# A change to a kernel

A Trainium2 kernel in raw Bass. Each change is traced through the code before it is run; then its result is given, and at the end why.

## The inputs

From the reference program:

~~~python
D_MODEL = 1024
BATCH = 1
SEQ = 256
DEPTH = 2
DEC_BATCH = 1
DEC_SEQ = 64
PAST_LEN = 512
CHUNK = 64
POOL_WINDOWS = (2, 4, 8, 16)
N_POOL_GROUPS = len(POOL_WINDOWS)
POOL_GW = D_MODEL // N_POOL_GROUPS
POOL_BUF = max(POOL_WINDOWS) - 1
WINDOW = 128
N_BACK = WINDOW // CHUNK
HEAD_DIM = 64
N_HEADS = D_MODEL // HEAD_DIM
N_KV_HEADS = 4
GROUP = N_HEADS // N_KV_HEADS
D_FF = 7 * D_MODEL // 2
N_EXPERTS = 8
TOP_K = 2
PLE_DIM = 256
EPS = 1e-6
N_A = DEPTH // 2
N_B = DEPTH - N_A
N_DENSE = (DEPTH + 1) // 2
N_MOE = DEPTH // 2
NEG = -1e30
kernel_name = 'yoco_pool_swa_sink_stream_step'
_drawn_inputs = setup_inputs
def setup_inputs(seed: int = 0) -> dict:
    key = jax.random.key(seed)
    ks = iter(jax.random.split(key, 40))
    f32 = jnp.float32
    def nrm(shape, scale=1.0):
        return jax.random.normal(next(ks), shape, f32) * scale
    kv_buf = _kv_buf_len()
    kvw = N_KV_HEADS * HEAD_DIM
    qw = N_HEADS * HEAD_DIM
    return {
        'x_prompt': nrm((BATCH, SEQ, D_MODEL)),
        'x_sample': nrm((DEC_BATCH, DEC_SEQ, D_MODEL)),
        'state_pool': nrm((N_A, DEC_BATCH, POOL_BUF, D_MODEL)),
        'cache_k': nrm((DEC_BATCH, kv_buf, N_KV_HEADS, HEAD_DIM)),
        'cache_v': nrm((DEC_BATCH, kv_buf, N_KV_HEADS, HEAD_DIM)),
        'p_prompt': nrm((DEPTH, BATCH, SEQ, PLE_DIM)),
        'p_sample': nrm((DEPTH, DEC_BATCH, DEC_SEQ, PLE_DIM)),
        'g_mix': 1.0 + nrm((DEPTH, D_MODEL), 0.05),
        'g_ffn': 1.0 + nrm((DEPTH, D_MODEL), 0.05),
        'g_ple': 1.0 + nrm((DEPTH, D_MODEL), 0.05),
        'g_kv': 1.0 + nrm((D_MODEL,), 0.05),
        'g_final': 1.0 + nrm((D_MODEL,), 0.05),
        'w_pool': nrm((N_A, N_POOL_GROUPS, POOL_GW, POOL_GW), POOL_GW ** -0.5),
        'pool_scale': 1.0 + nrm((N_A, D_MODEL), 0.1),
        'w_q': nrm((N_B, D_MODEL, qw), D_MODEL ** -0.5),
        'b_q': nrm((N_B, qw), 0.02),
        'w_k': nrm((D_MODEL, kvw), D_MODEL ** -0.5),
        'b_k': nrm((kvw,), 0.02),
        'w_v': nrm((D_MODEL, kvw), D_MODEL ** -0.5),
        'b_v': nrm((kvw,), 0.02),
        'w_o': nrm((N_B, qw, D_MODEL), qw ** -0.5),
        'sinks': nrm((N_B, N_HEADS), 0.5),
        'w1_dense': nrm((N_DENSE, D_MODEL, D_FF), D_MODEL ** -0.5),
        'w3_dense': nrm((N_DENSE, D_MODEL, D_FF), D_MODEL ** -0.5),
        'w2_dense': nrm((N_DENSE, D_FF, D_MODEL), D_FF ** -0.5),
        'w_router': nrm((N_MOE, D_MODEL, N_EXPERTS), D_MODEL ** -0.5),
        'b_router': nrm((N_MOE, N_EXPERTS), 0.01),
        'w1_moe': nrm((N_MOE, N_EXPERTS, D_MODEL, D_FF), D_MODEL ** -0.5),
        'w3_moe': nrm((N_MOE, N_EXPERTS, D_MODEL, D_FF), D_MODEL ** -0.5),
        'w2_moe': nrm((N_MOE, N_EXPERTS, D_FF, D_MODEL), D_FF ** -0.5),
        'w_ple_proj': nrm((DEPTH, PLE_DIM, D_MODEL), PLE_DIM ** -0.5),
        'w_ple_gate': nrm((DEPTH, D_MODEL, D_MODEL), D_MODEL ** -0.5),
    }
def setup_inputs(seed=0):
    import zlib
    import numpy as np
    out = dict(_drawn_inputs(seed))
    spreads = {}
    factors = {'g_ple': 2.957, 'b_q': 8.0, 'b_k': 3.053, 'sinks': 34.518, 'b_router': 4.858, 'b_v': 2.674}
    for name, (base, spread) in spreads.items():
        noise = np.random.default_rng([zlib.crc32(name.encode()), seed]).standard_normal(out[name].shape)
        drawn = base * np.exp(spread * noise) if base else spread * noise
        out[name] = __import__('jax').numpy.asarray(drawn.astype(out[name].dtype))
    for name, factor in factors.items():
        out[name] = (out[name] * factor).astype(out[name].dtype)
    return out
~~~

## The kernel

This version passes the check below. Parts that the changes do not touch are left out, as marked.

~~~python
import concourse.bass as bass
from concourse import mybir
from contextlib import ExitStack
F32 = mybir.dt.float32
F32R = mybir.dt.float32r
BF16 = mybir.dt.bfloat16
I32 = mybir.dt.int32
U32 = mybir.dt.uint32
ALU = mybir.AluOpType
ACT = mybir.ActivationFunctionType
AX = mybir.AxisListType
P = 128
D, TP, TS = 1024, 256, 64
T = TP + TS
KC = D // P
FF = 3584
FC = FF // P
NE = 8
HIST = 15
WINDOWS = (2, 4, 8, 16)
BAND = P + HIST
PLE = 256
NEG = -1e30
EPS = 1e-6
G_MIX0, G_FFN0, G_PLE0, G_KV, G_MIX1, G_FFN1, G_PLE1, G_FIN, POOL_SC, B_Q, B_K, B_V = range(12)
NVEC = 12
UNIT, NRAW, NSPL = 2048, 6, 3
Q_POOL = 0
Q_UP = 1
NUP = FF // 256
Q_DOWN = Q_UP + 2 * NUP
Q_PROJ = Q_DOWN + NUP
Q_GATE = Q_PROJ + 1
Q_K, Q_V = Q_GATE + 4, Q_GATE + 5
Q_Q = Q_V + 1
Q_O = Q_Q + 4
Q_EMB = Q_O + 4
Q_MOE = Q_EMB + 1
NBK = 7
SEQ = [("g", 0), ("u", 0)]
# ... lines 41 to 43 left out
NU = 2 * len(SEQ)
POS = {s: 2 * n for n, s in enumerate(SEQ)}
QBANK = (4, 6, 4, 6)
PVBANK = (7, 4)
ORDS = ((4, 5, 6, 7, 0, 1, 2, 3), (0, 1, 2, 3, 4, 5, 6, 7))
EBANK = (4, 5, 6, 0, 2, 3, 7, 5)
STATB = {1: 7, 2: 7, 3: 7, 4: 7, 5: 7, 6: 7}
assert POS["d", 0] == KC
NSLOT = NU // 2 + 3
NBACK = NU - 20
assert NU % NRAW == 0 and NU % NSPL == 0 and NRAW % NSPL == 0
RND = NU // NRAW
def build(nc, A):
    ctx = ExitStack()
    with ctx:
        def sb(name, shape, dt=F32):
            return ctx.enter_context(nc.sbuf_tensor("s_" + name, shape, dt))
        def sem(name):
            return ctx.enter_context(nc.semaphore(name))
        PS = ctx.enter_context(nc.psum_tensor("PS", [P, 8, 512], F32))
        raw = sb("raw", [P, NRAW, UNIT])
        Sh, Sl = sb("Sh", [P, NSPL, UNIT], F32R), sb("Sl", [P, NSPL, UNIT], F32R)
        NA = 12 * T
        Ah, Al = sb("Ah", [P, NA], F32R), sb("Al", [P, NA], F32R)
        G = sb("G", [P, FC * T])
        xT = sb("xT", [P, KC, T])
        hT = sb("hT", [P, KC, T])
# ... lines 71 to 83 left out
        wr = sb("wr", [P, KC, NE])
        br = sb("br", [P, NE])
        lgT = sb("lgT", [NE, T])
# ... lines 87 to 105 left out
        PT = sb("PT", [P, T], F32R)
# ... lines 107 to 109 left out
        y_dram = nc.dram_tensor("y_dram", (T + P, D), F32, kind="Internal").ap()
        rows_dram = nc.dram_tensor("rows_dram", (T, D), F32, kind="Internal").ap()
        cnt = sb("cnt", [1, 4])
        extra = sb("extra", [1, 1], I32)
        def view(t, a, n, k=None):
            v = t[:, a:a + n]
            return v if k is None else v.rearrange("p (k n) -> p k n", k=k)
        sq3 = view(sq, 0, KC * T, KC)
        Ah3, Al3 = view(Ah, 0, KC * T, KC), view(Al, 0, KC * T, KC)
        PA = (KC * T, 3072)
# ... lines 120 to 126 left out
        def operand(a, s, c):
            return view(a, KC * T + T * c, T) if s == 3 and c < 3 else view(a, T * c, T)
        guT = view(G, 0, FC * T, FC)
        GUOFF = [2 * T * n for n in (5, 0, 1, 2, 5, 0, 2, 5)]
        sig, gtm, ep3s = view(G, 0, 2 * T, 2), view(G, 2 * T, 2 * T, 2), (view(G, 4 * T, KC * T, KC), sq3)
        xw, yrows = view(G, 4 * T, KC * T, KC), view(G, 12 * T, 3 * D, 3)
        def squared(k):
            return sq3 if k < 5 else hT
        NKEY = TP + 128 + TS
# ... lines 136 to 163 left out
        sq_ready, stat_done, std_ready, x_ready = sem("sq_ready"), sem("stat_done"), sem("std_ready"), sem("x_ready")
        sum_ready, sgr_ready, gm_ready, gsc_ready, kvs_ready, qs_ready = (sem(n) for n in ("sum_ready", "sgr_ready", "gm_ready", "gsc_ready", "kvs_ready", "qs_ready"))
        h_ready, hh_ready, hl_ready = sem("h_ready"), sem("hh_ready"), sem("hl_ready")
# ... lines 167 to 173 left out
        lgT_done, lgT_ready = sem("lgT_done"), sem("lgT_ready")
# ... lines 175 to 190 left out
        def _(sp):
            def load(q, src, r=0):
                if q >= NRAW:
                    sp.wait_ge(lo_ready, r * NRAW + (q - NRAW + 1))
                if not isinstance(r, int):
                    sp.sem_inc(slots_freed, 1)
                sp.dma_start(raw[:, q % NRAW, :], src).then_inc(raw_loaded[q % NRAW], 16)
            def trunk(q):
                load(q, A["w_trunk"][q])
            def trunk_at(q, r):
                load(q, A["w_trunk"][bass.ds(r * NRAW + q, 1)].rearrange("a p n -> p (a n)"), r)
            def expert(e, n, r=0):
                load(Q_MOE + n, A["w_moe"][bass.ds(e * NU + n, 1)].rearrange("a p n -> p (a n)"), r)
# ... lines 204 to 217 left out
            sp.dma_start(sinks[:, :], A["sinks"]).then_inc(small_loaded, 16)
            sp.dma_start(wr[:, :, :], A["w_router"].rearrange("(k p) n -> p k n", p=P)).then_inc(small_loaded, 16)
            sp.dma_start(pT[:, :].rearrange("p (k t) -> p k t", k=2), A["pT"][0].rearrange("(k p) t -> p k t", p=P)).then_inc(p_loaded, 16)
            with sp.Fori(0, 3) as i:
# ... lines 222 to 244 left out
            for half in range(2):
                for t in range(3):
                    r = TS if t == 2 else P
                    o = 512 * half
                    sp.wait_ge(hrow_ready, 3 * half + t + 1)
                    sp.dma_start(rows_dram[P * t:P * t + r, o:o + 512], hrow[0:r, t, o:o + 512]).then_inc(rows_stored, 16)
            sp.wait_ge(xrow_loaded, 16)
# ... lines 252 to 276 left out
        NCONST = 13
# ... lines 278 to 284 left out
            def step(ins):
                steps[0] += 1
                ins.then_inc(built, 1)
                pool.wait_ge(built, steps[0])
# ... lines 289 to 332 left out
            def gather_rows(count):
                pool.wait_ge(ix_ready, count)
                pool.sem_inc(fetch_begun, 1)
                pool.indirect_dma_start(xrow, None, rows_dram, bass.IndirectOffsetOnAxis(ix[:, 0:1], 0)).then_inc(xrow_loaded, 16)
# ... lines 337 to 358 left out
        def _(act):
# ... lines 360 to 363 left out
            def hi(q, r=0):
                act.wait_ge(raw_loaded[q % NRAW], r * 16 + 16 * (q // NRAW + 1))
                if q >= NSPL:
                    act.wait_ge(unit_done, r * NRAW + (q - NSPL + 1))
                for o in (0, UNIT // 2):
                    nc.scalar.activation(Sh[:, q % NSPL, o:o + UNIT // 2], raw[:, q % NRAW, o:o + UNIT // 2], ACT.Copy).then_inc(hi_ready, 1)
            tables = [0]
            def table(f):
                tables[0] += 1
                nc.scalar.activation(spare[:, tables[0]:tables[0] + 1], eps[:, :], f)
            def squares(k, c0, c1):
                for c in range(c0, c1):
                    act.wait_ge(x_ready, KC * (k - 1) + c + 1)
                    nc.scalar.activation(squared(k)[:, c, :], xT[:, c, :], ACT.Square).then_inc(sq_ready, 1)
            def root(k):
                act.wait_ge(stat_done, k + 1)
                nc.scalar.activation(std[:, :], PS[:, STATB[k], 0:T], ACT.Sqrt, bias=eps[:, :], scale=1.0 / D).then_inc(std_ready, 1)
            def root_columns(k):
                act.wait_ge(stat_done, k + 1)
                nc.scalar.activation(stdc[:, 0:2], PS[:, STATB[k], 0:2], ACT.Sqrt, bias=eps[:, :], scale=1.0 / D)
                nc.scalar.activation(stdc[0:TS, 2:3], PS[0:TS, STATB[k], 2:3], ACT.Sqrt, bias=eps[0:TS, :], scale=1.0 / D).then_inc(std_ready, 1)
            def weighted(g, k, c0, c1):
                out = hT if k == 4 else xw
                for c in range(c0, c1):
                    act.wait_ge(x_ready, KC * (k - 1) + c + 1)
                    nc.scalar.activation(out[:, c, :], xT[:, c, :], ACT.Copy, scale=vec[:, g, c:c + 1]).then_inc(h_ready, 1)
            def high_g(s, g, k, c0=0, c1=KC):
                for c in range(c0, c1):
                    act.wait_ge(x_ready, KC * (k - 1) + (c | (k == 1)) + 1)
                    nc.scalar.activation(operand(Ah, s, c), xT[:, c, :], ACT.Copy, scale=vec[:, g, c:c + 1]).then_inc(hh_ready, 1)
            act.wait_ge(consts, 2)
            table(ACT.Sqrt)
            for t in range(3):
                r = TS if t == 2 else P
# ... lines 398 to 402 left out
            for c in range(KC):
                act.wait_ge(band_done, c + 1)
                nc.scalar.activation(Ah3[:, c, :], PS[:, c, 0:T], ACT.Copy).then_inc(hh_ready, 1)
            hi(1)
            hi(2)
# ... lines 408 to 412 left out
            def silu(r, b):
                act.wait_ge(gm_ready, r * 3 + (b + 1))
                act.wait_ge(gu_ready, r * 6 + (2 * b + 2))
                nc.scalar.activation(sg, gmt, ACT.Silu).then_inc(silu_done, 2)
            def high_gu(d, src):
                o = GUOFF[d]
                nc.scalar.activation(view(Ah, o, 2 * T), src, ACT.Copy).then_inc(gh_ready, 1)
            def six_units(i, j0=0):
                for j in range(j0, 6):
                    if j % 2 == 0:
                        silu(i, j // 2)
                    hi(Q_UP + j + NSPL, i)
# ... lines 425 to 444 left out
            hi(Q_PROJ + 1)
            table(ACT.Sqrt)
            act.wait_ge(p_loaded, 16)
            nc.scalar.activation(view(Ah, PA[0], 2 * T), pT[:, :], ACT.Copy).then_inc(ph_ready, 1)
            def embedding(layer, q, n):
                if n < KC - 1:
                    act.wait_ge(part_done, 7 * (15 + layer) + n + 1)
                else:
                    act.wait_ge(unit_done, q + 1)
                c = ORDS[layer][n]
                nc.scalar.activation(ep3s[layer][:, c, :], PS[:, EBANK[n] if layer else c, 0:T], ACT.Copy).then_inc(eple_ready, 1)
            def gate_phase(layer, k, s, g, q, r, ahead):
                for c in range(KC):
# ... lines 458 to 462 left out
                squares(k, 0, KC)
                table(ACT.Sqrt)
                if ahead:
                    hi(q + 3, r)
# ... lines 467 to 478 left out
                if layer:
                    for c in (KC - 2, KC - 1):
                        squares(k + 1, c, c + 1)
                        weighted(G_FIN, k + 1, c, c + 1)
                    table(ACT.Sqrt)
                    root_columns(k + 1)
                    act.wait_ge(rs_ready, 2)
                    for t in range(3):
                        r = TS if t == 2 else P
                        act.wait_ge(hrow_done, 7 + t)
                        nc.scalar.activation(yrows[0:r, t, 0:512], PS[0:r, t, :], ACT.Copy, scale=rsc[0:r, t:t + 1]).then_inc(yfirst_ready, 1)
            gate_phase(0, 2, 2, G_PLE0, Q_PROJ, 0, True)
            act.wait_ge(unit_done, Q_PROJ + 5)
            high_g(3, G_KV, 3, 3, KC)
            squares(3, 0, KC)
            table(ACT.Sqrt)
            hi(Q_GATE + 6)
            for c in range(KC):
# ... lines 497 to 506 left out
            for a in range(2):
                nc.scalar.activation(kTt[:, a, 0:TP], hT[:, a, 0:TP], ACT.Identity, bias=vec[:, B_K, a:a + 1])
                nc.scalar.activation(kTt[:, a, TP + 128:NKEY], hT[:, a, TP:T], ACT.Identity,
                                     bias=vec[:, B_K, a:a + 1]).then_inc(k_ready, 1)
            act.wait_ge(kvs_ready, 2)
            for a in range(2):
                nc.scalar.activation(vT[:, a, :], hT[:, 2 + a, :], ACT.Identity, bias=vec[:, B_V, a:a + 1]).then_inc(vT_ready, 1)
            hi(Q_V + 3)
            act.wait_ge(p_loaded, 32)
            nc.scalar.activation(view(Ah, PA[1], 2 * T), pT[:, :], ACT.Copy).then_inc(ph_ready, 1)
            def query(u):
                act.wait_ge(qs_ready, u + 1)
                for c in (2 * u, 2 * u + 1):
                    nc.scalar.activation(qT[:, c, :], hT[:, 4 + 2 * (u % 2) + c % 2, :], ACT.Identity, bias=vec[:, B_Q, c:c + 1]).then_inc(q_ready, 1)
                if u < 3:
                    hi(Q_Q + u + 3)
            def exps(j):
                b0, o = 2 * (j % 2), 25 * (j % 2)
                neg, acc = st[:, o + 5:o + 10], st[:, o + 15:o + 20]
                act.wait_ge(max_ready, j + 1)
                if j >= 2:
                    act.wait_ge(pT_done, 2 * j - 2)
                for h in range(2):
                    nc.scalar.activation(pp[:, b0 + h, 0:256], PS[:, b0 + h, 0:256], ACT.Exp, scale=0.125,
                                         bias=neg[:, h:h + 1], accum_out=acc[:, h:h + 1])
                    nc.scalar.activation(pp[:, b0 + h, 256:384], PS[:, b0 + h, 256:384], ACT.Exp, scale=0.125,
                                         bias=neg[:, 2 + h:3 + h], accum_out=acc[:, 2 + h:3 + h])
                nc.scalar.activation(psm[:, j % 2, 0:192].rearrange("p (b n) -> p b n", b=2), PS[:, b0:b0 + 2, 384:480], ACT.Exp,
                                     scale=0.125, bias=neg[:, 4:5], accum_out=acc[:, 4:5])
                nc.scalar.activation(st[:, o + 20:o + 25], st[:, o + 10:o + 15], ACT.Exp).then_inc(exp_done, 1)
            def high_o(j):
                act.wait_ge(pv_done, j + 1)
                nc.scalar.activation(Ah3[:, j, :], PS[:, PVBANK[j % 2], 0:T], ACT.Copy).then_inc(oh_ready, 1)
            table(ACT.Exp)
            query(0)
            query(1)
            query(2)
            exps(0)
            exps(1)
            query(3)
            for j in range(KC):
                if 1 <= j < KC - 1:
                    exps(j + 1)
                for n in range(2):
                    act.wait_ge(pT_done, 2 * j + n + 1)
                    nc.scalar.activation(pTr[:, 2 * (j % 2) + n, :], PS[:, 5 + n, :], ACT.Copy).then_inc(pT_ready, 1)
                if j:
                    high_o(j - 1)
            high_o(KC - 1)
            hi(Q_O + 2)
            table(ACT.Sqrt)
            hi(Q_O + 3)
            for u in range(4):
                for c in (2 * u, 2 * u + 1):
                    squares(4, c, c + 1)
                    weighted(G_FFN1, 4, c, c + 1)
                if u < 2:
                    hi(Q_O + u + 4)
            act.wait_ge(lgT_done, 1)
            nc.scalar.activation(lgT[:, :], PS[0:NE, 1, 0:T], ACT.Copy).then_inc(lgT_ready, 1)
            root_columns(4)
            act.wait_ge(rs_ready, 1)
            for n in range(6):
                half, t = n // 3, n % 3
                r = TS if t == 2 else P
                act.wait_ge(hrow_done, n + 1)
                nc.scalar.activation(hrow[0:r, t, 512 * half:512 * half + 512], PS[0:r, EBANK[n], :], ACT.Copy,
                                     scale=rsc[0:r, t:t + 1]).then_inc(hrow_ready, 1)
            table(ACT.Exp)
            act.wait_ge(top_ready, 1)
            nc.scalar.activation(rt[:, :, 1], rt[:, :, 0], ACT.Exp).then_inc(gexp_ready, 1)
            embedding(1, Q_EMB, 0)
            embedding(1, Q_EMB, 1)
            table(ACT.Silu)
            def high_x(hf, count):
                act.wait_ge(gath_done, count)
                nc.scalar.activation(view(Ah, 512 * hf, 512), PS[:, 1 + 3 * hf, :], ACT.Copy).then_inc(xh_ready, 1)
            hi(Q_O + 6)
            for n in range(2, KC):
                embedding(1, Q_EMB, n)
            high_x(0, 1)
            high_x(1, 2)
            hi(Q_O + 7)
            act.wait_ge(routed, 1)
            m = act.value_load(extra[0:1, 0:1], min_val=0, max_val=2)
            def turn(at, last):
                def high_t(b):
                    act.wait_ge(t_done, at(NBK) + (b + 1))
                    nc.scalar.activation(view(Ah, 1024 + 512 * (b % 2), 512), PS[:, 0, :], ACT.Copy).then_inc(th_ready, 1)
                for n in range(NU):
                    kind, b = SEQ[n // 2]
                    if n % 2 and kind == "g":
                        act.wait_ge(unit_done, at(NU) + (Q_MOE + n + 1))
                        nc.scalar.activation(sgm[:, b % 2, :], PS[:, 2 + 2 * (b % 2), :], ACT.Silu).then_inc(msilu_done, 1)
                    if n % 2 == 0 and kind == "u" and b:
                        high_t(b - 1)
                    if n == NU - 4:
                        if not last:
                            high_x(0, at(2) + 3)
                            high_x(1, at(2) + 4)
                        high_t(NBK - 1)
                    if n == NU - 1:
                        act.wait_ge(unit_done, at(NU) + (Q_MOE + NU))
                        act.wait_ge(gs_ready, at(1) + 1)
                        if not last:
                            act.wait_ge(y_summed, at(16) + 64)
                        for hf in range(2):
                            if last:
                                nc.scalar.activation(view(ysh, 512 * hf, 512), PS[:, 6 + hf, :], ACT.Copy, scale=gs[:, 0:1]).then_inc(yh_ready, 1)
                            else:
                                nc.scalar.activation(yrow[:, 512 * hf:512 * hf + 512], PS[:, 6 + hf, :], ACT.Copy,
                                                     scale=gs[:, 0:1]).then_inc(y_ready, 1)
                    hi(Q_MOE + n + NSPL, at(RND))
# ... lines 620 to 625 left out
        def _(pe):
            def mm(out, w, m, start, stop, **kw):
                return nc.tensor.matmul(out, w, m, start=start, stop=stop, **kw)
            def mm3(out, wh, wl, xh, xl, start, stop, **kw):
                mm(out, wh, xh, start, False, **kw)
                mm(out, wh, xl, False, False, **kw)
                return mm(out, wl, xh, False, stop, **kw)
            def unit(q, k, r=0):
                pe.wait_ge(lo_ready, r * NRAW + (q + 1))
                return (s[:, q % NSPL, :].rearrange("p (k n) -> p k n", k=k) for s in (Sh, Sl))
            def dense(out, wh, wl, c, xh, xl, ready=None):
                for k in range(KC):
                    if ready:
                        pe.wait_ge(ready[0], ready[1] + k + 1)
                    last = mm3(out, wh[:, k, P * c:P * c + P], wl[:, k, P * c:P * c + P], xh[:, k, :], xl[:, k, :], k == 0, k == KC - 1)
                return last
            def norm(k):
                pe.wait_ge(sum_ready, k)
                mm(PS[:, STATB[k], 0:T], ones[:, :], squared(k)[:, 0, :], True, True).then_inc(stat_done, 1)
            def norm_columns(k):
                pe.wait_ge(sum_ready, k)
                for t in range(3):
                    r = TS if t == 2 else P
                    last = mm(PS[0:r, STATB[k], t:t + 1], squared(k)[:, 0, P * t:P * t + r], ones[:, 0:1], True, True)
                last.then_inc(stat_done, 1)
            def banded(t, c):
                g, r = c // 2, TS + HIST if t == 2 else P
                o, n, w = ((0, BAND, first), (P, P, steady), (TP, TS, tail))[t]
                return mm(PS[:, c, o:o + n], hrows[0:r, t, P * c:P * c + P], w[0:r, g, 0:n], t == 0, t == 2, skip_group_check=True)
            pe.sem_inc(stat_done, 1)
            pe.wait_ge(hrows_ready, 1)
# ... lines 657 to 665 left out
            def pooled(g):
                wh, wl = unit(Q_POOL, KC)
                pe.wait_ge(hl_ready, 2 * g + 2)
                for c in (2 * g, 2 * g + 1):
                    o = P * (c % 2)
                    for i in (2 * g, 2 * g + 1):
                        last = mm3(PS[:, c, 0:T], wh[:, i, o:o + P], wl[:, i, o:o + P], Ah3[:, i, :], Al3[:, i, :], i == 2 * g, i == 2 * g + 1)
                    last.then_inc(unit_done if c == KC - 1 else part_done, 1)
# ... lines 674 to 694 left out
            def chunk_by_chunk(q, banks, s, left=None):
                w = [tuple(unit(q + n, KC)) for n in range(len(banks))]
                for k in range(KC):
                    pe.wait_ge(hl_ready, KC * s + k + 1)
                    for (wh, wl), bank in zip(w, banks):
                        for f in range(2):
                            last = mm3(PS[:, bank + f, 0:T], wh[:, k, P * f:P * f + P], wl[:, k, P * f:P * f + P], operand(Ah, s, k), operand(Al, s, k),
                                       k == 0, k == KC - 1, skip_group_check=True)
                    if left is not None and k < KC - 1:
                        last.then_inc(left, 1)
                last.then_inc(unit_done, len(banks))
            def first_units():
                w = [tuple(unit(Q_UP, KC))]
                def part(n, k):
                    for f in range(2):
                        last = mm3(PS[:, 2 * n + f, 0:T], w[n][0][:, k, P * f:P * f + P], w[n][1][:, k, P * f:P * f + P], Ah3[:, k, :], Al3[:, k, :],
                                   k == 0, k == KC - 1, skip_group_check=True)
                    return last
                pe.wait_ge(x_ready, 2)
                for k in range(4):
# ... lines 715 to 734 left out
            def down_unit(d, r=0):
                wh, wl = unit(Q_DOWN + d, 2, r)
                pe.wait_ge(gl_ready, r * 6 + (d + 1))
                o = GUOFF[d]
                gh, gl = view(Ah, o, 2 * T, 2), view(Al, o, 2 * T, 2)
                for c in range(KC):
                    if d == 0 and c == 4:
                        pe.wait_ge(gu_ready, 2 * NUP + 2)
                    for f in range(2):
                        last = mm3(PS[:, (c + 4) % 8, 0:T], wh[:, f, P * c:P * c + P], wl[:, f, P * c:P * c + P], gh[:, f, :], gl[:, f, :],
                                   d == 0 and f == 0, True, skip_group_check=True)
                    last.then_inc(unit_done if c == KC - 1 else part_done, 1)
            down_unit(0)
            down_unit(1)
            with pe.Fori(0, 2) as i:
                for d in range(2, 8):
                    down_unit(d, i)
            def embed(layer, q, ns):
                wh, wl = unit(q, 2)
                pe.wait_ge(pl_ready, layer + 1)
                pAh, pAl = (view(x, PA[layer], 2 * T, 2) for x in (Ah, Al))
                for n in ns:
                    c = ORDS[layer][n]
                    bank = EBANK[n] if layer else c
                    if not layer:
                        pe.wait_ge(x_ready, KC + n + 1)
                    elif n < 6:
                        pe.wait_ge(hrow_ready, n + 1)
                    elif n == 7:
                        pe.wait_ge(eple_ready, KC + 2)
                    for i in range(2):
                        last = mm3(PS[:, bank, 0:T], wh[:, i, P * c:P * c + P], wl[:, i, P * c:P * c + P], pAh[:, i, :], pAl[:, i, :], i == 0, i == 1)
                    last.then_inc(unit_done if n == KC - 1 else part_done, 1)
            def gate_phase(layer, k, s, q, r):
                order = ORDS[layer]
                if not layer:
                    embed(layer, q, range(KC))
                for u in range(4):
                    wh, wl = unit(q + 1 + u, KC, r)
# ... lines 774 to 782 left out
                if layer:
                    def turned(t, c, bank):
                        r = TS if t == 2 else P
                        return nc.tensor.transpose(PS[0:r, bank, P * (c % 4):P * (c % 4) + P], xw[:, c, P * t:P * t + r], ident[:, :])
                    pe.wait_ge(h_ready, KC + 4)
                    for t in range(3):
                        for c in range(4):
                            last = turned(t, c, t)
                        last.then_inc(hrow_done, 1)
                    pe.wait_ge(h_ready, KC + 7)
                    for t in range(3):
                        for c in range(4, 7):
                            turned(t, c, 3 + t)
                    pe.wait_ge(gsc_ready, KC * 2)
                    norm_columns(k + 1)
                    pe.wait_ge(h_ready, KC + 8)
                    for t in range(3):
                        turned(t, 7, 3 + t).then_inc(hrow_done, 1)
# ... lines 801 to 805 left out
            def scores(j):
                a, b0 = j // 4, 2 * (j % 2)
                def part(b, half, c0, cols, q0, keys):
                    o = 64 * b
                    return mm(PS[64 * half:64 * half + 64, b0 + b, c0:c0 + cols], qT[o:o + 64, j, q0:q0 + 64],
                              kTt[o:o + 64, a, keys:keys + cols], True, True, skip_group_check=True)
                def sample(b, half):
                    o = 64 * b
                    return mm(PS[o:o + 64, b0 + half, 384:480], qT[o:o + 64, j, TP:T],
                              kTt[o:o + 64, a, TP + 96 * half:TP + 96 * half + 96], True, True, skip_group_check=True)
                sample(0, 1)
                sample(1, 0).then_inc(crossed, 1)
# ... lines 818 to 848 left out
                        for a in range(2):
                            o = 256 * (t % 2) + P * a
                            last = nc.tensor.transpose(PS[0:n, t // 2, o:o + P], vT[:, a, P * t:P * t + n], ident[:, :])
                    last.then_inc(vt_done, 1)
            def transposed(j):
                for n in range(2):
                    pe.wait_ge(p_ready, 2 * j + n + 1)
                    if j == 0:
                        pe.wait_ge(qs_ready, n + 3)
                    if j:
                        pe.wait_ge(pT_ready, 2 * j + n - 1)
                    for blk in range(4):
                        src = psm[:, j % 2, P * n:P * n + P] if blk == 3 else pp[:, 2 * (j % 2) + n, P * blk:P * blk + P]
                        last = nc.tensor.transpose(PS[:, 5 + n, P * blk:P * blk + P], src, ident[:, :])
                    last.then_inc(pT_done, 1)
            def outputs(j):
                a = j // 4
                pe.wait_ge(pT_ready, 2 * j + 2)
                if j >= 2:
                    pe.wait_ge(ol_ready, j - 1)
                for step in range(5):
                    for b in range(2):
                        o, h, bank = 64 * b, 2 * (j % 2) + b, PVBANK[j % 2]
                        vc = slice(64 * (2 * a + b), 64 * (2 * a + b) + 64)
                        if step < 2:
                            mm(PS[o:o + 64, bank, P:2 * P], vv[:, step, vc], pTr[:, h, P * step:P * step + P], step == 0, step == 1, skip_group_check=True)
                        elif step == 2:
                            mm(PS[o:o + 64, bank, 0:P], vv[:, 0, vc], pTr[:, h, 2 * P:3 * P], True, True, skip_group_check=True)
                        elif step == 3:
                            mm(PS[o:o + 64, bank, TP:T], vv[:, 3, vc], pTr[:, 2 * (j % 2), 384 + o:384 + o + 64], True, False, skip_group_check=True)
                        else:
                            last = mm(PS[o:o + 64, bank, TP:T], vv[0:64, 2, vc], pTr[0:64, 2 * (j % 2) + 1, 384 + o:384 + o + 64], False, True, skip_group_check=True)
                last.then_inc(pv_done, 1)
            for j in range(KC):
                if j < KC - 2:
                    pe.wait_ge(q_ready, j + 3)
                    pe.wait_ge(exp_done, j + 1)
                    scores(j + 2)
                transposed(j)
                if j:
                    outputs(j - 1)
            outputs(KC - 1)
            def rows(half):
                for t in range(3):
                    r = TS if t == 2 else P
                    for q in range(4):
                        last = nc.tensor.transpose(PS[0:r, EBANK[3 * half + t], P * q:P * q + P], hT[:, 4 * half + q, P * t:P * t + r], ident[:, :])
                    last.then_inc(hrow_done, 1)
            for u in range(4):
                wh, wl = unit(Q_O + u, KC)
                if u >= 2:
                    pe.wait_ge(x_ready, 3 * KC + 2 * u - 2)
                for f in range(2):
                    dense(PS[:, 2 * (u % 2) + f, 0:T], wh, wl, f, Ah3, Al3, (ol_ready, 0)).then_inc(unit_done if f else half_done, 1)
            pe.wait_ge(h_ready, 4)
            rows(0)
            pe.wait_ge(small_loaded, 48)
            pe.wait_ge(h_ready, 6)
            for k in range(KC):
                if k >= 6:
                    pe.wait_ge(h_ready, k + 1)
                last = mm(PS[0:NE, 1, 0:T], wr[:, k, :], hT[:, k, :], k == 0, k == KC - 1)
            last.then_inc(lgT_done, 1)
            norm_columns(4)
            pe.wait_ge(lgT_ready, 1)
            for t in range(3):
                r = TS if t == 2 else P
                last = nc.tensor.transpose(PS[0:r, 1, NE * t:NE * t + NE], lgT[:, P * t:P * t + r], ident[0:NE, 0:NE])
            last.then_inc(lg_done, 1)
            rows(1)
            pe.wait_ge(sel_ready, 1)
            for t in range(4):
                for i in range(min(t, 2) + 1):
                    w = trib if i == t else onesb
                    last = mm(PS[:, 1, 8 * t:8 * t + 8], w[:, :], sel[:, i, :], i == 0, i == min(t, 2))
            last.then_inc(pos_done, 1)
            def gather(count):
                pe.wait_ge(xrow_loaded, count * 16)
                for hf in range(2):
                    for c in range(4):
                        last = nc.tensor.transpose(PS[:, 1 + 3 * hf, P * c:P * c + P], xrow[:, 512 * hf + P * c:512 * hf + P * c + P], ident[:, :])
                    last.then_inc(gath_done, 1)
            def slot_info():
                for t in range(3):
                    last = mm(PS[:, 1, 0:5], Pm[:, t, :], tg[:, t, :], t == 0, t == 2)
                last.then_inc(slots_done, 1)
            embed(1, Q_EMB, range(1))
            pe.wait_ge(number_ready, 1)
            for t in range(3):
                last = mm(PS[:, 1, 0:2], Pm[:, t, :], tg[:, t, 0:2], t == 0, t == 2)
            last.then_inc(number_done, 1)
            embed(1, Q_EMB, range(1, KC))
            pe.wait_ge(P_ready, 1)
            slot_info()
            pe.wait_ge(eple_ready, KC + 1)
            pe.wait_ge(sn_ready, 1)
            gather(1)
            pe.wait_ge(eple_ready, KC + 8)
            pe.wait_ge(routed, 1)
            m = pe.value_load(extra[0:1, 0:1], min_val=0, max_val=2)
            def turn(at, last):
                def up(kind, b, h):
                    n = POS[kind, b] + h
                    bank = 2 + 2 * (b % 2) + (kind == "u")
                    if kind == "g" and b == 0:
                        pe.wait_ge(xl_ready, at(2) + (h + 1))
                    if kind == "g" and b != 1 and h == 0:
                        pe.wait_ge(gum_ready, at(NBK) + (b + 1 if b == 0 else b))
                    wh, wl = unit(Q_MOE + n, 4, at(RND))
                    for k in range(4):
                        done = mm3(PS[:, bank, :], xgh[:, 4 * h + k, :], xgl[:, 4 * h + k, :], wh[:, k, :], wl[:, k, :],
                                   h == 0 and k == 0, h == 1 and k == 3)
                    done.then_inc(unit_done, 1)
                def transposes(b):
                    pe.wait_ge(gum_ready, at(NBK) + (b + 2))
                    pe.wait_ge(tl_ready, at(NBK) + (b + 1))
                    for q in range(4):
                        done = nc.tensor.transpose(PS[:, 0, P * q:P * q + P], gum[:, b % 2, P * q:P * q + P], ident[:, :])
                    done.then_inc(t_done, 1)
                def down(b, h):
                    if h == 0:
                        pe.wait_ge(tl_ready, at(NBK) + (b + 2))
                    if b == 0 and h == 0:
                        pe.wait_ge(y_ready, at(2) + 2)
                    wh, wl = unit(Q_MOE + POS["d", b] + h, 2, at(RND))
                    for f in range(2):
                        if POS["d", b] + h == NU - 4 and f == 1:
                            transposes(NBK - 1)
                        for hf in range(2):
                            j = 4 * (b % 2) + 2 * h + f
                            done = mm3(PS[:, 6 + hf, :], gth[:, j, :], gtl[:, j, :], wh[:, f, 512 * hf:512 * hf + 512], wl[:, f, 512 * hf:512 * hf + 512],
                                       b == 0 and h == 0 and f == 0, b == NBK - 1 and h == 1 and f == 1)
                    done.then_inc(unit_done, 1)
                def earlier(c):
                    if c == 0:
                        pe.wait_ge(y_back, 48)
                    else:
                        pe.wait_ge(y_added, c)
                    for t in range(3):
                        r = TS if t == 2 else P
                        done = nc.tensor.transpose(PS[:, 1, P * t:P * t + r], yback[0:r, t, P * c:P * c + P], ident[0:r, 0:r])
                    done.then_inc(yT_done, 1)
# ... lines 991 to 1013 left out
            for c in range(KC):
                if c == KC // 2:
                    pe.wait_ge(yl_ready, 2)
                o = slice(P * c, P * c + P)
                mm(PS[:, c, 0:T], ysh[:, o], PT[:, :], True, False)
                mm(PS[:, c, 0:T], ysl[:, o], PT[:, :], False, True).then_inc(scat_done, 1)
            gate_phase(1, 5, 5, Q_MOE + NU - 1, end)
        @block.vector
        def _(v):
            links = [0]
            def link(ins):
                links[0] += 1
                ins.then_inc(chain, 1)
                v.wait_ge(chain, links[0])
            def lo(q, r=0):
                for half in range(2):
                    v.wait_ge(hi_ready, r * (2 * NRAW) + (2 * q + half + 1))
                    o = half * (UNIT // 2)
                    last = nc.vector.tensor_tensor(Sl[:, q % NSPL, o:o + UNIT // 2], raw[:, q % NRAW, o:o + UNIT // 2],
                                                   Sh[:, q % NSPL, o:o + UNIT // 2].bitcast(F32), ALU.subtract)
                last.then_inc(lo_ready, 1)
            def low(out, x, high, done):
                return nc.vector.tensor_tensor(out, x, high.bitcast(F32), ALU.subtract).then_inc(done, 1)
            def norm(k):
                v.wait_ge(std_ready, k + 1)
                link(nc.vector.reciprocal(rstd[:, :], std[:, :]))
            def low_g(s, g, c):
                v.wait_ge(hh_ready, KC * s + c + 1)
                nc.vector.scalar_tensor_tensor(out=operand(Al, s, c), in0=xT[:, c, :], scalar=vec[:, g, c:c + 1], in1=operand(Ah, s, c).bitcast(F32),
                                               op0=ALU.mult, op1=ALU.subtract).then_inc(hl_ready, 1)
            def tree(k):
                v.wait_ge(sq_ready, KC * k + KC)
                q3 = squared(k)
                for n in (4, 2):
                    link(nc.vector.tensor_tensor(q3[:, 0:n, :], q3[:, 0:n, :], q3[:, n:2 * n, :], ALU.add))
                nc.vector.tensor_tensor(q3[:, 0, :], q3[:, 0, :], q3[:, 1, :], ALU.add).then_inc(sum_ready, 1)
            def added(k, c):
                v.wait_ge(sq_ready, KC * k + c + 1)
                ins = nc.vector.tensor_tensor(squared(k)[:, 0, :], squared(k)[:, 0, :], squared(k)[:, c, :], ALU.add)
                if c < KC - 1:
                    link(ins)
                else:
                    ins.then_inc(sum_ready, 1)
# ... lines 1057 to 1064 left out
            def band(g, w):
                v.wait_ge(built, 4 * g + 4)
                nc.vector.tensor_copy(first[:, g, w - 1:BAND], steady[:, g, w - 1:BAND])
                nc.vector.tensor_copy(first[:, g, 0:w - 1], head[:, 0:w - 1])
                nc.vector.tensor_copy(tail[0:TS, g, :], steady[0:TS, g, 0:TS])
                nc.vector.tensor_copy(tail[TS:TS + HIST, g, :], steady[TS:TS + HIST, g, BAND - TS:BAND]).then_inc(bands, 1)
            def normed(t):
                r = TS if t == 2 else P
                v.wait_ge(std3_ready, t + 1)
                link(nc.vector.reciprocal(rs[0:r, t:t + 1], std3[0:r, t:t + 1]))
                v.wait_ge(g_loaded, 16)
                nc.vector.scalar_tensor_tensor(out=hrows[0:r, t, :], in0=xrows[0:r, t, :], scalar=rs[0:r, t:t + 1], in1=gB[0:r, :],
                                               op0=ALU.mult, op1=ALU.mult).then_inc(hrows_ready, 1)
# ... lines 1078 to 1110 left out
            def glu_dense(r, b, out):
                bank = 6 if isinstance(r, int) and r == 0 and b == 1 else 2
                v.wait_ge(silu_done, r * 6 + (2 * b + 4))
                nc.vector.tensor_tensor(sg, sg, rstd2, ALU.mult).then_inc(sgr_ready, 1)
                v.wait_ge(sgr_ready, r * 3 + (b + 1))
                v.wait_ge(unit_done, r * 6 + (Q_UP + 2 * b + 2))
                nc.vector.tensor_tensor(out, sg, PS[:, bank:bank + 2, 0:T], ALU.mult).then_inc(gu_ready, 2)
            def gate_scaled(r, b):
                bank = 4 if isinstance(r, int) and r == 0 and b == 1 else 0
                v.wait_ge(silu_done, r * 6 + (2 * b + 2))
                v.wait_ge(unit_done, r * 6 + (Q_UP + 2 * b + 1))
                nc.vector.tensor_tensor(gmt, PS[:, bank:bank + 2, 0:T], rstd2, ALU.mult).then_inc(gm_ready, 1)
            def six_units(i, at, j0=0):
                for j in range(j0, 6):
                    if j % 2:
                        glu_dense(i, j // 2, at(j // 2))
                    else:
                        gate_scaled(i, j // 2)
                    lo(Q_UP + j + NSPL, i)
# ... lines 1130 to 1134 left out
            def low_gu(d, src):
                low(view(Al, GUOFF[d], 2 * T), src, view(Ah, GUOFF[d], 2 * T), gl_ready)
# ... lines 1137 to 1201 left out
            for a in range(2):
                nc.vector.tensor_tensor(hT[:, 2 * a:2 * a + 2, :], PS[:, 2 * a:2 * a + 2, 0:T], rstd2, ALU.mult).then_inc(kvs_ready, 1)
            lo(Q_K + 3)
            def low_p1():
                v.wait_ge(ph_ready, 2)
                low(view(Al, PA[1], 2 * T), pT[:, :], view(Ah, PA[1], 2 * T), pl_ready)
            def query_scaled(u):
                if u >= 2:
                    v.wait_ge(q_ready, 2 * u - 2)
                v.wait_ge(unit_done, Q_Q + u + 1)
                nc.vector.tensor_tensor(hT[:, 4 + 2 * (u % 2):6 + 2 * (u % 2), :], PS[:, QBANK[u]:QBANK[u] + 2, 0:T], rstd2,
                                        ALU.mult).then_inc(qs_ready, 1)
            query_scaled(0)
# ... lines 1215 to 1232 left out
            def maxima(j):
                b0, o = 2 * (j % 2), 25 * (j % 2)
                mx, neg, ds_ = (st[:, o + 5 * i:o + 5 * i + 5] for i in range(3))
                v.wait_ge(score_done, j + 1)
                nc.vector.reduce_max(mx[:, 0:2], PS[:, b0:b0 + 2, 0:256], AX.X)
                nc.vector.reduce_max(mx[:, 2:4], PS[:, b0:b0 + 2, 256:384], AX.X)
                link(nc.vector.reduce_max(mx[:, 4:5], PS[:, b0:b0 + 2, 384:480], AX.XY))
                link(nc.vector.scalar_tensor_tensor(out=mx, in0=mx, scalar=0.125, in1=sinks[:, 5 * j:5 * j + 5], op0=ALU.mult, op1=ALU.max))
                nc.vector.tensor_scalar(neg, mx, -1.0, None, ALU.mult)
                nc.vector.tensor_tensor(ds_, sinks[:, 5 * j:5 * j + 5], mx, ALU.subtract).then_inc(max_ready, 1)
            def probabilities(j):
                b0, o = 2 * (j % 2), 25 * (j % 2)
                acc, es = st[:, o + 15:o + 20], st[:, o + 20:o + 25]
                v.wait_ge(exp_done, j + 1)
                link(nc.vector.tensor_tensor(acc, acc, es, ALU.add))
                link(nc.vector.reciprocal(acc, acc))
                nc.vector.tensor_scalar(psm[:, j % 2, 0:192], psm[:, j % 2, 0:192], acc[:, 4:5], None, ALU.mult)
                for h in range(2):
                    nc.vector.tensor_scalar(pp[:, b0 + h, 0:256], pp[:, b0 + h, 0:256], acc[:, h:h + 1], None, ALU.mult)
                    nc.vector.tensor_scalar(pp[:, b0 + h, 256:384], pp[:, b0 + h, 256:384], acc[:, 2 + h:3 + h], None, ALU.mult).then_inc(p_ready, 1)
            def low_o(j):
                v.wait_ge(oh_ready, j + 1)
                low(Al3[:, j, :], PS[:, PVBANK[j % 2], 0:T], Ah3[:, j, :], ol_ready)
# ... lines 1256 to 1300 left out
            def column(c):
                return rt[:, :, c:c + 1].broadcast_to([P, 3, NE])
# ... lines 1303 to 1311 left out
            def one_hots(e, steps):
                v.wait_ge(stepped, steps)
                for t in range(3):
                    nc.vector.tensor_scalar(Pm[:, t, :], iota[:, 0:P], posm[:, t, bass.ds(e, 1)], None, ALU.is_equal)
                nc.vector.tensor_copy(tg[:, :, 2:5], gpart[:, :, bass.ds(e, 1), :]).then_inc(P_ready, 1)
                v.wait_ge(P_ready, steps)
                nc.vector.tensor_scalar(posm[:, :, bass.ds(e, 1)], posm[:, :, bass.ds(e, 1)], float(-P), None, ALU.add).then_inc(stepped, 1)
            def low_x(hf, count):
                v.wait_ge(xh_ready, count)
                low(view(Al, 512 * hf, 512), PS[:, 1 + 3 * hf, :], view(Ah, 512 * hf, 512), xl_ready)
            def take_slots(count):
                v.wait_ge(slots_done, count)
                nc.vector.reduce_sum(sn[:, 0:1], PS[:, 1, 0:2], AX.X)
                nc.vector.reduce_sum(sn[:, 1:2], PS[:, 1, 2:5], AX.X).then_inc(sn_ready, 1)
                v.wait_ge(sn_ready, count)
                nc.vector.tensor_scalar(ix[:, :], sn[:, 0:1], float(T), float(T - 1), ALU.add, ALU.min).then_inc(ix_ready, 1)
            def place_slots(count):
                nc.vector.scalar_tensor_tensor(out=empty[:, :], in0=sn[:, 0:1], scalar=0.0, in1=slot[:, :],
                                               op0=ALU.is_ge, op1=ALU.mult).then_inc(empty_ready, 1)
                v.wait_ge(empty_ready, count)
                nc.vector.scalar_tensor_tensor(out=ixn[:, :], in0=sn[:, 0:1], scalar=float(T), in1=empty[:, :],
                                               op0=ALU.add, op1=ALU.add).then_inc(ixn_ready, 1)
            def use_gates(count):
                nc.vector.tensor_copy(gs[:, :], sn[:, 1:2]).then_inc(gs_ready, 1)
# ... lines 1336 to 1370 left out
                def low_t(b):
                    v.wait_ge(th_ready, at(NBK) + (b + 1))
                    o = 1024 + 512 * (b % 2)
                    low(view(Al, o, 512), PS[:, 0, :], view(Ah, o, 512), tl_ready)
# ... lines 1375 to 1438 left out
def kernel(**inputs):
# ... lines 1440 to 1443 left out
    def chunks(x):
        return x.reshape(KC, P).T
# ... lines 1446 to 1455 left out
    for j in range(8):
        for b in range(2):
            sink[:, 5 * j + b] = sink[:, 5 * j + 2 + b] = sk[heads[2 * j + b]]
            sink[64 * b:64 * b + 64, 5 * j + 4] = sk[heads[2 * j + b]]
    def rows(w, n):
        return w.reshape(n, -1, P, w.shape[1]).transpose(0, 2, 1, 3).reshape(n, P, UNIT)
    def columns(w, u):
        return rows(w[:, 256 * u:256 * u + 256], 1)
# ... lines 1464 to 1498 left out
    for name, x in ins.items():
        arrays["in_" + name] = np.ascontiguousarray(x)
        A[name] = nc.dram_tensor("in_" + name, x.shape, mybir.dt.from_np(x.dtype), kind="ExternalInput").ap()
    for name, shape in outs.items():
        A[name] = nc.dram_tensor("out_" + name, shape, F32, kind="ExternalOutput").ap()
# ... lines 1504 to 1507 left out
    def keys(x):
        return np.ascontiguousarray(x.reshape(4, 64, 128).transpose(2, 0, 1))[None]
# ... lines 1510 to 1513 left out
~~~

## The check

Each version is built for the chip and then run in the instruction-level simulator with its race detector on. The run must end, and the outputs must be finite and agree with the reference within bounds. A version can fail by a data race, a semaphore race, a deadlock, NaN or inf, wrong values, a read of memory that it has not written, or a refusal by the build. The simulator fills memory that was never written with NaN and refuses most reads of bytes that still belong to an earlier tile. The race detector takes semaphore waits and drains, with what follows from them, as order. Queue order serves between TensorE's matmuls and transposes, except in the row-tile case below; on another engine it does not order a compute instruction's write after an earlier compute instruction's read, whatever the distance. It also counts as data races, when nothing orders them, two engines on one PSUM bank and 32-partition quadrant, reads included; two matmuls from different row tiles of one tiling mode into one bank and quadrant; and two Pool instructions in which different Q7 cores both read or both write the same 16 partitions, the cores being counted from each operand's start partition. A wait on an engine's compute instruction covers its earlier compute instructions. Most reads of SBUF or PSUM bytes last written under another tensor's name are refused, padding included.

## Change 1, to the kernel above

~~~diff
--- before.py
+++ after.py
@@ -562,17 +562,18 @@
                     weighted(G_FFN1, 4, c, c + 1)
                 if u < 2:
                     hi(Q_O + u + 4)
-            act.wait_ge(lgT_done, 1)
-            nc.scalar.activation(lgT[:, :], PS[0:NE, 1, 0:T], ACT.Copy).then_inc(lgT_ready, 1)
             root_columns(4)
             act.wait_ge(rs_ready, 1)
             for n in range(6):
                 half, t = n // 3, n % 3
                 r = TS if t == 2 else P
+                if n == 3:
+                    table(ACT.Exp)
+                    act.wait_ge(lgT_done, 1)
+                    nc.scalar.activation(lgT[:, :], PS[0:NE, 1, 0:T], ACT.Copy).then_inc(lgT_ready, 1)
                 act.wait_ge(hrow_done, n + 1)
                 nc.scalar.activation(hrow[0:r, t, 512 * half:512 * half + 512], PS[0:r, EBANK[n], :], ACT.Copy,
                                      scale=rsc[0:r, t:t + 1]).then_inc(hrow_ready, 1)
-            table(ACT.Exp)
             act.wait_ge(top_ready, 1)
             nc.scalar.activation(rt[:, :, 1], rt[:, :, 0], ACT.Exp).then_inc(gexp_ready, 1)
             embedding(1, Q_EMB, 0)
@@ -888,8 +889,8 @@
                 if j:
                     outputs(j - 1)
             outputs(KC - 1)
-            def rows(half):
-                for t in range(3):
+            def rows(half, blocks=(0, 1, 2)):
+                for t in blocks:
                     r = TS if t == 2 else P
                     for q in range(4):
                         last = nc.tensor.transpose(PS[0:r, EBANK[3 * half + t], P * q:P * q + P], hT[:, 4 * half + q, P * t:P * t + r], ident[:, :])
@@ -904,24 +905,28 @@
             rows(0)
             pe.wait_ge(small_loaded, 48)
             pe.wait_ge(h_ready, 6)
-            for k in range(KC):
-                if k >= 6:
-                    pe.wait_ge(h_ready, k + 1)
-                last = mm(PS[0:NE, 1, 0:T], wr[:, k, :], hT[:, k, :], k == 0, k == KC - 1)
+            def logits(k):
+                return mm(PS[0:NE, 1, 0:T], wr[:, k, :], hT[:, k, :], k == 0, k == KC - 1)
+            logits(0)
+            norm_columns(4)
+            for k in range(1, KC):
+                last = logits(k)
             last.then_inc(lgT_done, 1)
-            norm_columns(4)
+            rows(1, (0,))
             pe.wait_ge(lgT_ready, 1)
             for t in range(3):
                 r = TS if t == 2 else P
                 last = nc.tensor.transpose(PS[0:r, 1, NE * t:NE * t + NE], lgT[:, P * t:P * t + r], ident[0:NE, 0:NE])
             last.then_inc(lg_done, 1)
-            rows(1)
+            rows(1, (1, 2))
+            embed(1, Q_EMB, range(1))
             pe.wait_ge(sel_ready, 1)
             for t in range(4):
                 for i in range(min(t, 2) + 1):
                     w = trib if i == t else onesb
                     last = mm(PS[:, 1, 8 * t:8 * t + 8], w[:, :], sel[:, i, :], i == 0, i == min(t, 2))
             last.then_inc(pos_done, 1)
+            embed(1, Q_EMB, range(1, 2))
             def gather(count):
                 pe.wait_ge(xrow_loaded, count * 16)
                 for hf in range(2):
@@ -932,12 +937,11 @@
                 for t in range(3):
                     last = mm(PS[:, 1, 0:5], Pm[:, t, :], tg[:, t, :], t == 0, t == 2)
                 last.then_inc(slots_done, 1)
-            embed(1, Q_EMB, range(1))
             pe.wait_ge(number_ready, 1)
             for t in range(3):
                 last = mm(PS[:, 1, 0:2], Pm[:, t, :], tg[:, t, 0:2], t == 0, t == 2)
             last.then_inc(number_done, 1)
-            embed(1, Q_EMB, range(1, KC))
+            embed(1, Q_EMB, range(2, KC))
             pe.wait_ge(P_ready, 1)
             slot_info()
             pe.wait_ge(eple_ready, KC + 1)
~~~

### Trace

1. The diff, hunk by hunk.
 - ACT: the copy `lgT` from `PS[0:NE, 1, 0:T]` moves behind three `hrow` copies. `table(ACT.Exp)` moves in front of it, inside `if n == 3`. Touched: `spare`, `lgT`, bank 1, `lgT_done`, `lgT_ready`.
 - PE: `rows(half)` gains `blocks`. It touches `hT`, the `EBANK` banks and `hrow_done`.
 - PE: the router loop becomes `logits(0)`, `norm_columns(4)`, `logits(1)` to `logits(7)`. The `h_ready` waits for k >= 6 are removed. `rows(1)` is split into block 0 and blocks 1, 2.
 - PE: `embed(1, Q_EMB, range(1))` moves before the `sel_ready` wait, and n = 1 moves after `pos_done`. The last call starts at n = 2. Banks 4 and 5 and `part_done` are touched.

2. ACT order. Old and new both reach `root_columns(4)`, which waits `stat_done` 5. Previously `lgT_done` 1 came before it, now after. PE signals `stat_done` in `norm_columns(4)`, ahead of every `logits(k)` with k >= 1, so `root_columns(4)` waits only on something PE has already issued. The copies n = 0, 1, 2 need `hrow_done` 1, 2, 3 from `rows(0)`, which PE issues before the logits. At n = 3 `lgT_done` 1 comes from `logits(7)`, and PE waits on nothing from ACT's later work before it. Then `hrow_done` 4 comes from `rows(1, (0,))`, issued before PE's wait on `lgT_ready`. No cycle is visible between these two engines.

3. The table load. `table(ACT.Exp)` runs an Exp over `eps` into one column of `spare`. The next ACTIVATEs are Copy, and the Trainium skill says cheap functions such as copy appear in every table set. The number of calls is unchanged, so the `spare` columns stay the same. This part is settled.

4. Banks of the interleaved groups. `logits(0)` opens a group in bank 1. `norm_columns(4)` writes `STATB[4]` = 7. The skill says a first matmul clears bits only in its own bank, so the open sum in bank 1 survives. `logits(1)` has start False and adds. `rows(1, (0,))` writes `EBANK[3]` = bank 0, not bank 1, while ACT reads bank 1. The banks close.

5. Is bank 0 free at `rows(1, (0,))`? Unit u = 2 wrote banks 0 and 1 for chunks 4 and 5. PE waited `h_ready` 6, which follows `weighted` on c = 5, which waits `x_ready` 3·8 + 6 = 30. That ordering covers the residual result of chunk 5. Blocks 1 and 2 use banks 2 and 3 (chunks 6 and 7), and come after `lgT_ready`, which ACT raises after its own waits on `x_ready` 32. No fault is found in the banks.

6. The waits removed with the old loop. At k = 6 it had `h_ready` 7, at k = 7 `h_ready` 8. The new code keeps only `pe.wait_ge(h_ready, 6)` before `logits(0)`. Question: what orders `logits(6)` and `logits(7)` after the writes of `hT[:, 6, :]` and `hT[:, 7, :]`? The writer is ACT, in this loop:
 `for c in (2 * u, 2 * u + 1): squares(4, c, c + 1); weighted(G_FFN1, 4, c, c + 1)`.
 For k = 4 `weighted` has `out = hT`, and increments `h_ready`. ACT's sequence at the end is `squares` 6, `weighted` 6, `squares` 7, `weighted` 7.

7. The only wait between `h_ready` 6 and the logits is in `norm_columns(4)`: `pe.wait_ge(sum_ready, 4)`. That increment is made on the Vector engine by `tree` or `added`, whichever the left-out call uses. Both wait for `sq_ready` up to `KC * k + KC` = 40, that is `squares` 7. A wait on an engine's compute instruction covers its earlier compute instructions, so `weighted` 6 is ordered before `sum_ready` 4. `logits(6)` is therefore safe.

8. For k = 7 the same chain ends one instruction short. `sq_ready` 40 is raised by `squares(4, 7, 8)`, and `weighted(G_FFN1, 4, 7, 8)`, which writes `hT[:, 7, :]`, comes after it on ACT. Its completion is known only through `h_ready` 8, or through a later ACT increment. Neither stands in front of `logits(7)`: after `sum_ready` 4 PE issues three column matmuls, `logits(1)` to `logits(6)`, then `mm(PS[0:NE, 1, 0:T], wr[:, 7, :], hT[:, 7, :], False, True)` with no wait.

9. Can another path close it? `stat_done` goes from PE to ACT, the wrong direction. `lgT_ready` is raised after the last logits. The `squared(4)` buffer is `sq3`, so the sum does not need `hT`. The dense units' waits (`lo_ready`, `x_ready`, `ol_ready`) precede `squares` 7, which needs unit 3's own result. The Vector lines between `low_o` and `column` are left out, so a Vector wait on `h_ready` there cannot be excluded. Neither printed summing function has one, and the sum has no use for it.

10. `rows(1, (0,))` reads `hT[:, 4 + q, 0:128]` for q = 0..3, so q = 3 reads chunk 7 as well, also before `lgT_ready`. It has the same gap. `rows(1, (1, 2))` follows `lgT_ready`, whose ACT copy is later than `weighted` 7, so it is ordered.

11. What the early read meets: `hT[:, 7, :]` held query scratch written by `query_scaled(3)`, so the bytes are finite and initialised. In real time `weighted` 7 probably finishes before Vector's sum and seven PE steps, so the value may often be right. The detector judges order by waits, and the write and the read have none.

12. The moved embeddings. n = 0 writes bank 4 after `hrow_ready` 1; n = 1 writes bank 5 after `hrow_ready` 2. Both copies come before ACT's n = 3, so the banks are drained. The order n = 0, 1, 2, ... is kept, hence the `part_done` counts hold. `embed(1, Q_EMB, ...)` needs `lo_ready` for that unit and `pl_ready` 2. ACT's `hi(Q_O + 4)` comes at u = 0, early. The Vector position of `lo(Q_EMB)` relative to its `pos_done` wait is left out, so a cycle there is neither shown nor excluded.

13. Weighing. The unordered pair is ACT's write of `hT[:, 7, :]` against PE's reads in `logits(7)` and `rows(1, (0,))`. It exists on every schedule, as the missing edge does not depend on timing. A deadlock through the embedding rests on unseen lines. Wrong values would need the late write to lose in time. The forecast is a data race on `hT` chunk 7.

Verdict before the run: it fails with a data race (chance of passing: 8 in 100).

### Result

The version failed with a data race.

~~~text
RaceCondition: Single-core race (core 0)
READ(s_hT) without proper synchronization with prior op WRITE(s_hT) which is Activation instruction #349, but this READ is only synchronized with Activation instructions through #348.
Prior Instruction I-1819 : ACT Activation wait:S[x_ready]>=32 out=[dt.float32@s_hT_set+2240:[[2560, 128], [1, 320]]] in=[dt.float32@s_xT_set+2240:[[2560, 128], [1, 320]], 0, dt.float32@s_vec_set+47:[[96, 128], [1, 1]], 0] func=ActivationFunctionType.Copy  update:S[h_ready]++1
Current Instruction I-5360 :  PE Matmult out=[dt.float32@PS_set+512:[[4096, 8], [1, 320]]] in=[dt.float32@s_hT_set+2240:[[2560, 128], [1, 320]], dt.float32@s_wr_set+56:[[64, 128], [1, 8]]] start_tensor_calc=False stop_tensor_calc=True tile_size=(128, 32) tile_position=(0, 0)  update:S[lgT_done]++1
~~~

## Trying a fix

Step 8 of the trace found this fault. ACT instruction #349, I-1819, is `weighted` on chunk 7: its wait `x_ready` 32 and offset 2240 = 7·320 fit. The reader I-5360 carries `lgT_done`, so it is `logits(7)`; PE is ordered only through #348, `squares` 7. PE needs `h_ready` 8 there.

~~~diff
--- before.py
+++ after.py
@@ -911,4 +911,6 @@
             norm_columns(4)
             for k in range(1, KC):
+                if k >= 6:
+                    pe.wait_ge(h_ready, k + 1)
                 last = logits(k)
             last.then_inc(lgT_done, 1)
~~~

The restored waits put `h_ready` 7 before `logits(6)` and `h_ready` 8 before `logits(7)`; the latter also covers the chunk 7 read of `rows(1, (0,))`. ACT raises both counts before `root_columns(4)`, needing only `x_ready`, so no cycle arises from them. The remaining risk is a second fault behind the first: the moved embeddings may wait for a unit whose Vector `lo` lies in left-out lines, likely after a wait on `pos_done`. Chance of passing: 77 in 100.

The patched version passed the check.

The run confirms that the two waits close the race in the simulator; the patched version was not run on a chip. The patch cures the fault: `h_ready` 8 stands before the read. It gives up only a start of `logits(7)` ahead of `weighted` 7. The `h_ready` 7 wait adds an edge that step 7 found already covered through `sum_ready` 4. No run tested either wait alone. The forecast's doubt about the moved embeddings rested on left-out lines.

## Why change 1 failed

The deciding rule is the check's: semaphore waits give order, and a wait on an engine's compute instruction covers its earlier compute instructions, not the one issued next. Before the change, `if k >= 6: pe.wait_ge(h_ready, k + 1)` in the logits loop protected these reads.

The Trainium skill's architecture page says that the engines run in parallel and that unsynchronised access to the same memory is a real hazard. On a chip PE could therefore read the old query scratch in chunk 7; this was not run.

The trace in hindsight. The verdict before the run was right, and steps 7 and 8 decided it. Step 9 left open a hidden Vector wait on `h_ready`; the message excludes one that covers this read. Step 10's second read of chunk 7 is not named by the message; the patched version orders it through the `h_ready` 8 wait before `logits(7)`. Step 12's doubt about a cycle through the moved embeddings rested on left-out lines; the patched version keeps that move and ran to the end in the simulator. Step 11's guess that the value would often be right in real time was not tested.

To carry over. When a loop with per-chunk waits is rewritten and a reduction's semaphore seems to replace them, find which producer instruction that semaphore really covers; here the square of chunk 7 was covered, but the weighted copy issued just after it was not.
